# A change to a kernel

A Trainium2 kernel in raw Bass. Each change is traced through the code before it is run; then its result is given, and at the end why.

## The inputs

From the reference program:

~~~python
D_MODEL = 1024
BATCH = 1
SEQ = 512
DEPTH = 1
CTX_LEN = 256
GRID_W = 64
N_MIXERS = 3
CHUNK = 64
Q_BLOCK = 128
EPS = 1e-6
GDN_HEADS = 8
GDN_DK = D_MODEL // GDN_HEADS
GDN_DV = D_MODEL // GDN_HEADS
GDN_CONV = 5
GDN_IN = 2 * GDN_HEADS * GDN_DK + 2 * GDN_HEADS * GDN_DV + 4 * GDN_HEADS
MLSTM_HEADS = 8
MLSTM_DQK = D_MODEL // (2 * MLSTM_HEADS)
MLSTM_DV = D_MODEL // MLSTM_HEADS
MLSTM_IN = 2 * MLSTM_HEADS * MLSTM_DQK + 2 * MLSTM_HEADS * MLSTM_DV + 4 * MLSTM_HEADS
ATTN_HEADS = 8
ATTN_KV_HEADS = 2
ATTN_GROUP = ATTN_HEADS // ATTN_KV_HEADS
ATTN_DH = D_MODEL // ATTN_HEADS
ATTN_IN = (ATTN_HEADS + 2 * ATTN_KV_HEADS) * ATTN_DH
ROPE_THETA = 10000.0
FFN_DIM = ((8 * D_MODEL // 3 + 127) // 128) * 128
FFN_CONV = 3
F32 = jnp.float32
DEPTH_2 = 2
MEM_LEN = 256
MASK_VALUE = -1e30
TINY = 1e-30
A_HEADS = 8
A_NOPE = 64
A_ROPE = 32
A_V = 64
A_Q_RANK = 384
A_KV_RANK = 256
A_QBLOCK = 128
B_HEADS = 8
B_DK = 128
B_DV = 64
B_CHUNK = 16
C_HEADS = 8
C_KV_HEADS = 2
def setup_inputs(seed=0):
    out = dict(first_inputs(seed))
    for name, value in second_inputs(seed + 1).items():
        if name != "x":
            out[name + "_2"] = value
    return out
def setup_inputs(seed=0):
    import zlib
    import numpy as np
    out = dict(_drawn_inputs(seed))
    spreads = {}
    factors = {'c_ctx': 3.87,
     'norm1_g': 5.922,
     'norm2_g': 5.338,
     'ffn_conv_b': 8.0,
     'gdn_norm_g': 8.0,
     'a_gq_2': 8.0,
     'a_gkv_2': 8.0,
     'b_gout_2': 6.671,
     'c_sink_2': 8.0,
     'g_x_2': 8.0,
     'g_mem_2': 8.0,
     'g_ffn_2': 2.676,
     'g_final_2': 2.821}
    for name, (base, spread) in spreads.items():
        noise = np.random.default_rng([zlib.crc32(name.encode()), seed]).standard_normal(out[name].shape)
        drawn = base * np.exp(spread * noise) if base else spread * noise
        out[name] = jnp.asarray(drawn.astype(out[name].dtype))
    for name, factor in factors.items():
        out[name] = (out[name] * factor).astype(out[name].dtype)
    return out
~~~

## The kernel

This version passes the check below. Parts that the changes do not touch are left out, as marked.

~~~python
import math
import numpy as np
import concourse.mybir as mybir
F32 = mybir.dt.float32
F32R = mybir.dt.float32r
ALU = mybir.AluOpType
ACT = mybir.ActivationFunctionType
AXX = mybir.AxisListType.X
EPS = 1e-6
BL = 1024
NRAW = 4
NHI = 3
FF = 2816
WIN_COLS = {}
_o = 0
for _n, _w in (("cq", 384), ("ckv", 256), ("kr", 32), ("bq", 1024), ("bff", 1024), ("bfb", 1024), ("bi", 512),
               ("bg", 512), ("q", 512), ("k", 128), ("v", 128), ("ga", 1024), ("gb", 1024), ("gc", 1024)):
    WIN_COLS[_n] = _o
    _o += _w
def const_table():
    i = np.arange(128)
    cols = {}
    parts = []
    def add(name, a):
        cols[name] = (sum(p.shape[1] for p in parts), a.shape[1])
        parts.append(np.ascontiguousarray(a, np.float32))
# ... lines 27 to 51 left out
def level_table():
    i = np.arange(128)
    r, c = i[:, None], i[None, :]
    out = []
    for d in range(2):
        for b in (1, 2, 4, 8, 16, 32, 64):
            pair = (r // (2 * b)) == (c // (2 * b))
            low = pair & ((r // b) % 2 == 1) & ((c // b) % 2 == 0)
            m = low if d == 0 else low.T
            out.append(np.where(m, -1.0, 0.0))
    return np.concatenate(out, 1).astype(np.float32)
# ... lines 63 to 75 left out
def vec_specs():
    specs = [("c", 8), ("c_ctx", 8), ("b_mod", 48), ("n1", 8), ("n2", 8), ("gconv", 120), ("fconv", 66), ("fcb", 22),
             ("gng", 1), ("fin1", 8), ("dtb", 16), ("alog", 16), ("blb", 32), ("fin2", 8), ("mem_relb", 8)]
    for l in range(2):
        specs += [(f"gmix{l}", 8), (f"gq{l}", 3), (f"gkv{l}", 2), (f"gout{l}", 1), (f"gx{l}", 8), (f"gmem{l}", 8),
                  (f"gffn{l}", 8), (f"sink{l}", 8)]
    cols, o = {}, 0
    for n, w in specs:
        cols[n] = (o, w)
        o += w
    return cols, o
def pack_vectors(a):
    cols, n = vec_specs()
    out = np.zeros((128, n), np.float32)
    def put(name, v):
        o, w = cols[name]
        out[:v.shape[0], o:o + w] = v
    def fold(v):
        return np.asarray(v).reshape(-1, 128).T
# ... lines 95 to 111 left out
    for l in range(2):
# ... lines 113 to 115 left out
        put(f"gout{l}", np.tile(np.asarray(a["b_gout_2"][l]), 2)[:, None])
# ... lines 117 to 121 left out
def pack_weights(a, plan, nblk):
    out = np.zeros((nblk, 128, BL), np.float32)
    for blk, off, (name, l, r0, cols), n in plan:
        w = np.asarray(a[name])[l] if l is not None else np.asarray(a[name])
        out[blk, :, off:off + n] = (w[r0:r0 + 128] if isinstance(r0, int) else w[r0])[:, cols]
    return out
class Eng:
    def __init__(self, sem):
        self.sem, self.n, self.q, self.seen = sem, 0, [], {}
    def wait(self, *toks):
        for t in toks:
            if t is None:
                continue
            if isinstance(t, list):
                self.wait(*t)
                continue
            sem, v = t
            key = id(sem)
            if self.seen.get(key, 0) < v:
                self.seen[key] = v
                self.q.append(("w", sem, v))
    def do(self, fn, *toks):
        self.wait(*toks)
        self.n += 1
        self.q.append(["i", fn, True])
        return (self.sem, self.n)
    def quiet(self, fn, *toks):
        self.wait(*toks)
        self.q.append(["i", fn, False])
    def mark(self):
        for it in reversed(self.q):
            if it[0] == "i":
                if not it[2]:
                    it[2] = True
                    self.n += 1
                return (self.sem, self.n)
        return None
    def emit(self, e):
        for it in self.q:
            if it[0] == "w":
                e.wait_ge(it[1], it[2])
            elif it[0] == "d":
                it[1](e).then_inc(it[2], 16)
            else:
                ins = it[1](e)
                if it[2]:
                    ins.then_inc(self.sem, 1)
class Slot:
    def __init__(self, ap):
        self.ap, self.free, self.held = ap, [], False
class Ring:
    def __init__(self, slots):
        self.slots, self.i = slots, 0
    def get(self):
        while True:
            s = self.slots[self.i % len(self.slots)]
            self.i += 1
            if not s.held:
                return s
    def hold(self):
        s = self.get()
        s.held = True
        return s
class Tile:
    pass
def bc4(ap, n=4):
    p, w = ap.shape
    return ap.unsqueeze(1).broadcast_to([p, n, w])
def bcl(ap, w):
    p, n = ap.shape
    return ap.unsqueeze(2).broadcast_to([p, n, w])
class Prog:
    def __init__(self, nc, ctx, d):
        self.nc, self.ctx, self.d = nc, ctx, d
        S = lambda n: ctx.enter_context(nc.semaphore(n))
        self.pe, self.act, self.dve, self.pool, self.sp = (Eng(S(f"s_{n}")) for n in ("pe", "act", "dve", "pool", "sp"))
        self.nsb = 0
        self.base = ((nc.sbuf_base + 63) // 64) * 64
        self.banks = Ring([Slot(ctx.enter_context(nc.psum_tensor(f"ps{i}", [128, 512], F32))[:, :]) for i in range(8)])
# ... lines 201 to 203 left out
        self.n_st = 0
        self.wsem = [S(f"s_w{i}") for i in range(NRAW)]
        self.ccols, _ = const_table()
        self.vcols, self.nv = vec_specs()
        nconst = sum(w for _, w in self.ccols.values())
        o = 0
        self.CON = self.sb("con", o, [128, nconst])
        o += nconst
        self.VEC = self.sb("vec", o, [128, self.nv])
        o += self.nv
        self.MISC = o
# ... lines 215 to 220 left out
        self.RAWO = o
        o += NRAW * BL
        self.HIO = o
        o += NHI * BL
        self.WORK = o
        self.END = (nc.sbuf_usable_end - self.base) // 4
        self.raw = self.sb("wraw", self.RAWO, [128, NRAW, BL])
        self.wlo = self.sb("wlo", self.RAWO, [128, NRAW, BL], F32R)
        self.whi = self.sb("whi", self.HIO, [128, NHI, BL], F32R)
        self.x = self.sb("x", self.X, [128, 8, 512])
# ... lines 231 to 234 left out
    def sb(self, name, off, shape, dt=F32):
        self.nsb += 1
        n = 1
        for s in shape[1:]:
            n *= s
        if hasattr(self, "END"):
            assert off + n <= self.END, (name, off, n, self.END)
        t = self.nc.alloc_sbuf_tensor_at(f"{name}_{self.nsb}", shape, dt, offset=self.base + 4 * off, align_bytes=4)
        return t[tuple(slice(None) for _ in shape)]
    def con(self, name):
        o, w = self.ccols[name]
        return self.CON[:, o:o + w]
    def vec(self, name):
        o, w = self.vcols[name]
        return self.VEC[:, o:o + w]
    def all(self):
        return [self.pe.mark(), self.act.mark(), self.dve.mark(), self.pool.mark()] + self.io
    def a(self, out, in_, func, *toks, bias=0.0, scale=1.0, acc=None):
        if acc is None:
            return self.act.do(lambda e: e.activation(out, in_, func, bias=bias, scale=scale), *toks)
        return self.act.do(lambda e: e.activation(out, in_, func, bias=bias, scale=scale, accum_out=acc), *toks)
    def tt(self, eng, out, a, b, op, *toks):
        return eng.do(lambda e: e.tensor_tensor(out, a, b, op), *toks)
    def ts(self, eng, out, a, s1, op0, *toks, s2=None, op1=None):
        if op1 is None:
            return eng.do(lambda e: e.tensor_scalar(out, a, s1, None, op0), *toks)
        return eng.do(lambda e: e.tensor_scalar(out, a, s1, s2, op0, op1), *toks)
    def stt(self, out, a, s, op0, b, op1, *toks):
        return self.dve.do(lambda e: e.scalar_tensor_tensor(out=out, in0=a, scalar=s, in1=b, op0=op0, op1=op1), *toks)
    def cp(self, eng, out, a, *toks):
        if eng is self.act:
            return self.a(out, a, ACT.Copy, *toks)
        return eng.do(lambda e: e.tensor_copy(out, a), *toks)
    def mm(self, out, lhsT, rhs, start, stop, *toks, skip=False):
        self.pe.quiet(lambda e: e.matmul(out, lhsT, rhs, start=start, stop=stop, skip_group_check=skip), *toks)
    def tr(self, out, in_, *toks):
        k = in_.shape[0]
        idn = self.con("id")[0:k, 0:k]
        self.pe.quiet(lambda e: e.transpose(out, in_, idn), *toks)
    def load(self, out, in_, *toks):
        self.sp.wait(*toks)
        sem = self.ctx.enter_context(self.nc.semaphore(f"s_ld{self.n_ld}"))
        self.n_ld += 1
        self.sp.q.append(("d", lambda e: e.dma_start(out, in_), sem))
        return (sem, 16)
    def store(self, out, in_, *toks):
        self.sp.wait(*toks)
        self.sp.q.append(("d", lambda e: e.dma_start(out, in_), self.s_st))
        self.n_st += 16
        return (self.s_st, self.n_st)
    def _issue(self, b):
        s = b % NRAW
        self.sp.wait(self.pe_done.get(b - NRAW))
        dst = self.raw[:, s, :]
        self.sp.q.append(("d", lambda e: e.dma_start(dst, self.wd[b]), self.wsem[s]))
        self.dmat[b] = (self.wsem[s], 16 * (b // NRAW + 1))
    def _split(self, b):
        hi, raw, lo = self.whi[:, b % NHI, :], self.raw[:, b % NRAW, :], self.wlo[:, b % NRAW, :]
        t = self.a(hi, raw, ACT.Copy, self.dmat[b], self.pe_done.get(b - NHI))
        t2 = self.tt(self.dve, lo, raw, hi.bitcast(F32), ALU.subtract, t, self.dmat[b])
        self.splitt[b] = [t, t2]
    def take(self, key, n):
        if self.off + n > BL:
            if self.blk < 0:
                for b in range(NRAW):
                    self._issue(b)
                self._split(0)
                self._split(1)
                self.blk = 0
            else:
                self.pe_done[self.blk] = self.pe.mark()
                self.blk += 1
                self._issue(self.blk + NRAW - 1)
                self._split(self.blk + 1)
            self.off = 0
        t = Tile()
        t.hi = self.whi[:, self.blk % NHI, self.off:self.off + n]
        t.lo = self.wlo[:, self.blk % NRAW, self.off:self.off + n]
        t.toks = self.splitt[self.blk]
        self.plan.append((self.blk, self.off, key, n))
        self.off += n
        return t
    def proj(self, keys, rhs, *toks, kt=None):
        nk = len(keys)
        for k, key in enumerate(keys):
            w = self.take(key, 128)
            for out, his, los in rhs:
                self.mm(out, w.hi, his[k], k == 0, False, w.toks, *toks, kt and kt[k])
                self.mm(out, w.hi, los[k], False, False)
                self.mm(out, w.lo, his[k], False, k == nk - 1)
        return self.pe.mark()
    def projT(self, keys, n, outs, his, los, *toks, kt=None):
        nk = len(keys)
        for k, key in enumerate(keys):
            w = self.take(key, n)
            for c, (out, first) in enumerate(outs):
                h, l = his[k][:, c * 128:(c + 1) * 128], los[k][:, c * 128:(c + 1) * 128]
                self.mm(out, h, w.hi, k == 0 and first, False, w.toks, *toks, kt and kt[k], skip=True)
                self.mm(out, l, w.hi, False, False, skip=True)
                self.mm(out, h, w.lo, False, k == nk - 1, skip=True)
        return self.pe.mark()
    def rroot(self, out, tmp, src, scale, *toks):
        n = out.shape[1]
        t = self.ts(self.dve, tmp, src, scale, ALU.mult, *toks, s2=EPS, op1=ALU.add)
        return self.tt(self.pool, out, tmp, self.con("mhalf")[:, 0:n], ALU.pow, t), t
    def rms(self, *a, **kw):
        return self.finish(self.rms_steps(*a, **kw))
    def finish(self, g):
        while True:
            try:
                next(g)
            except StopIteration as e:
                return e.value
    def rms_steps(self, xs, T, D, gains, dst, sq, *toks, shifts=None, pre=None, late=None):
        P, nk, nt = self, len(xs), T // 128
        ts = [pre]
        if pre is None:
            ts = []
            for k in range(nk):
                if k % 2 == 0:
                    ts.append(P.a(sq[k], xs[k], ACT.Square, *toks))
                else:
                    ts.append(P.tt(P.dve, sq[k], xs[k], xs[k], ALU.mult, *toks))
            yield
        b = P.banks.get()
        for c in range(nt):
            for k in range(len(ts)):
                P.mm(b.ap[:, c:c + 1], sq[k][:, c * 128:(c + 1) * 128], P.con("ones")[:, 0:1], k == 0, k == len(ts) - 1,
                     ts[k], b.free)
        tp = P.pe.mark()
        sm = P.sml.get()
        r, te = P.rroot(sm.ap[:, 0:nt], sm.ap[:, 8:8 + nt], b.ap[:, 0:nt], 1.0 / D, tp, sm.free)
        b.free = [te]
        yield
        b = P.banks.get()
        for c in range(nt):
            P.mm(b.ap[:, c * 128:(c + 1) * 128], sm.ap[:, c:c + 1].broadcast_to([128, 128]), P.con("id"), True, True,
                 r, b.free)
        tp = P.pe.mark()
        sm.free = [tp]
        outs, last = [None] * nk, None
        vs = {}
        for k in range(nk + 1):
            if k < nk:
                g = gains[:, k:k + 1]
                s = None if dst[0] == "f32" else P.tmp.get()
                v = dst[1][k] if s is None else s.ap[:, 0:T]
                last = P.stt(v, xs[k], g, ALU.mult, b.ap[:, 0:T], ALU.mult, tp, s and s.free, late, *toks)
                vs[k] = s, v, last
                outs[k] = [last]
            if k == 0 or dst[0] == "f32":
                continue
            s, v, tv = vs[k - 1]
            hi, lo = dst[1][k - 1], dst[2][k - 1]
            if shifts is None:
                t1 = P.a(hi, v, ACT.Copy, tv, tp)
                t2 = P.tt(P.dve if k % 2 else P.pool, lo, v, hi.bitcast(F32), ALU.subtract, t1, tv)
            else:
                sh = shifts[:, k - 1:k]
                t1 = P.a(hi, v, ACT.Identity, tv, tp, bias=sh)
                t2 = P.stt(lo, v, sh, ALU.add, hi.bitcast(F32), ALU.subtract, t1, tv)
            s.free = [t1, t2]
            outs[k - 1] = [t1, t2]
        b.free = [last]
        return outs
    def squares(self, border, off=None):
        o = self.WORK if off is None else off
        self.acc = self.sb("acc", o, [128, 512])
        self.accs = Ring([Slot(self.sb("accs", o + 512 + 512 * i, [128, 512])) for i in range(2)])
        self.acct = None
        self.accb = border
    def square(self, j, t):
        P = self
        if j == 0:
            P.acct = P.a(P.acc, P.x[:, j, :], ACT.Square, t, P.accb)
            return
        s = P.accs.get()
        t1 = P.a(s.ap, P.x[:, j, :], ACT.Square, t, s.free, P.accb)
        P.acct = P.tt(P.dve, P.acc, P.acc, s.ap, ALU.add, t1, P.acct)
        s.free = [P.acct]
    def split(self, hi, lo, src, *toks, eng=None):
        t1 = self.a(hi, src, ACT.Copy, *toks)
        t2 = self.tt(eng or self.dve, lo, src, hi.bitcast(F32), ALU.subtract, t1, *toks)
        return [t1, t2]
    def setup(self):
        P, d = self, self.d
        t = [P.load(P.CON, d["consts"]), P.load(P.VEC, d["vecs"]), P.load(P.x, d["xT"])]
        P.lvl = P.sb("lvl", P.BIAS, [128, 14, 128])
        t.append(P.load(P.lvl, d["levels"].rearrange("p (a b) -> p a b", b=128)))
        P.t0 = t
        m = P.MISC
        P.modv = P.sb("modv", m, [128, 48, 2])
        P.gain = P.sb("gain", m + 96, [128, 4, 8])
        P.svec = P.sb("svec", m + 144, [128, 8, 2])
        P.shi = P.sb("shi", m + 160, [128, 8, 2], F32R)
        P.slo = P.sb("slo", m + 176, [128, 8, 2], F32R)
        P.lb = P.sb("lb", m + 192, [128, 2, 2, 2, 8])
        P.lbt = P.sb("lbt", m + 256, [128, 6, 16])
        P.sml = Ring([Slot(P.sb("sml", m + 384 + 64 * i, [128, 64])) for i in range(8)])
        P.ps = P.sb("pst", m + 896, [128, 256])
        for e in (P.pe, P.act, P.dve, P.pool):
            e.wait(t)
    def mod_group(self, g):
        P = self
        b = P.banks.get()
        for k in range(8):
            w = P.take(("w_mod", 0, k * 128, slice(g * 512, g * 512 + 512)), 512)
            P.mm(b.ap[0:2, :], P.shi[:, k, :], w.hi, k == 0, False, w.toks, b.free, P.t_s)
            P.mm(b.ap[0:2, :], P.slo[:, k, :], w.hi, False, False)
            P.mm(b.ap[0:2, :], P.shi[:, k, :], w.lo, False, k == 7)
        row = P.mrow.get()
        t = P.cp(P.act, row.ap, b.ap[0:2, :], P.pe.mark(), row.free)
        b.free = [t]
        yield
        b = P.banks.get()
        for c in range(4):
            P.tr(b.ap[:, 2 * c:2 * c + 2], row.ap[:, c * 128:c * 128 + 128], t, b.free)
        tp = P.pe.mark()
        row.free = [tp]
        t = P.tt(P.dve, P.modv[:, 4 * g:4 * g + 4, :], b.ap[:, 0:8].rearrange("p (c v) -> p c v", v=2),
                 bcl(P.vec("b_mod")[:, 4 * g:4 * g + 4], 2), ALU.add, tp)
        b.free = [t]
        P.t_mod = t
    def block1(self):
        P, d = self, self.d
        W = P.WORK
        P.setup()
        cc = P.VEC[:, P.vcols["c"][0]:P.vcols["c"][0] + 16].rearrange("p (v k) -> p k v", v=2)
        t = P.a(P.svec, cc, ACT.Sigmoid)
        t = P.tt(P.dve, P.svec, P.svec, cc, ALU.mult, t)
        P.t_s = P.split(P.shi, P.slo, P.svec, t)
        HHI = P.sb("hhi", W, [128, 8, 512], F32R)
        HLO = P.sb("hlo", W + 4096, [128, 8, 512], F32R)
        HSQ = P.sb("hsq", W, [128, 8, 512])
        CHI = P.sb("chi", W + 8192, [128, 8, 256], F32R)
        CLO = P.sb("clo", W + 10240, [128, 8, 256], F32R)
        CSQ = P.sb("csq", W + 8192, [128, 8, 256])
        QT = P.sb("qt", W + 12288, [128, 4, 512])
        KT = P.sb("kt", W + 14336, [128, 4, 768])
        KM = P.sb("km", W + 17408, [128, 6, 512])
        VM = P.sb("vm", W + 20480, [128, 6, 512])
        SS = P.sb("ss", W + 23552, [128, 2, 512])
        G = W + 24576
        bar = P.sb("bar", G, [128, 6, 2, 2, 8])
        beta = P.sb("beta", G + 192, [128, 6, 2, 8])
        gg = P.sb("gg", G + 288, [128, 6, 2, 8])
        tmpa = P.sb("tmpa", G + 384, [128, 6, 2, 8])
        tmpb = P.sb("tmpb", G + 480, [128, 6, 2, 8])
        ex = P.sb("ex", G + 576, [128, 3, 6, 2, 8])
        nbe = P.sb("nbe", G + 864, [128, 6, 2, 8])
        ea = P.sb("ea", G + 960, [128, 2, 8])
        U = W + 25600
        P.tmp = Ring([Slot(P.sb("tmp", U + 4096 + 512 * i, [128, 512])) for i in range(4)])
        CT = P.sb("ctxt", U, [128, 8, 256])
        OT = P.sb("ot", P.X, [128, 8, 512])
        tc = P.load(CT, d["ctxT"])
        ks = range(8)
        P.mrow = Ring([Slot(P.sb("mrow", W + 12288 + 512 * i, [2, 512])) for i in range(2)])
        tg = []
        norms = [P.rms_steps([CT[:, k, :] for k in ks], 256, 1024, P.gain[:, 1, :],
                             ("split", [CHI[:, k, :] for k in ks], [CLO[:, k, :] for k in ks]),
                             [CSQ[:, k, :] for k in ks], tc, shifts=P.modv[:, 0:8, 1], late=tg),
                 P.rms_steps([P.x[:, k, :] for k in ks], 512, 1024, P.gain[:, 0, :],
                             ("split", [HHI[:, k, :] for k in ks], [HLO[:, k, :] for k in ks]),
                             [HSQ[:, k, :] for k in ks], shifts=P.modv[:, 0:8, 0], late=tg)]
        old = None
        for j in range(4):
            g = P.mod_group(j)
            next(g)
            if old is not None:
                next(old, None)
            if j < 2:
                next(norms[1 - j])
            else:
                next(norms[3 - j])
            old = g
        next(old, None)
        g1 = P.vec("n1")
        tg += [P.stt(P.gain[:, v, :], P.modv[:, 8:16, v], 1.0, ALU.add, g1, ALU.mult, P.t_mod) for v in range(2)]
        kl, kc = (P.finish(g) for g in norms[::-1])
        lat = ([HHI[:, k, :] for k in ks], [HLO[:, k, :] for k in ks])
        ctx = ([CHI[:, k, :] for k in ks], [CLO[:, k, :] for k in ks])
        th = [kl, kc]
        kt = [kl[k] + kc[k] for k in ks]
        hi6 = lambda n, k: (CHI[:, k, n * 128:n * 128 + 128], CLO[:, k, n * 128:n * 128 + 128]) if n < 2 else (
            HHI[:, k, (n - 2) * 128:(n - 1) * 128], HLO[:, k, (n - 2) * 128:(n - 1) * 128])
        def steps():
            b = P.banks.get()
            for k in ks:
                w = P.take(("gdn_w_in", 0, k * 128, slice(4096, 4128)), 32)
                for n in range(6):
                    h, l = hi6(n, k)
                    o = b.ap[:, n * 32:n * 32 + 32]
                    P.mm(o, h, w.hi, k == 0 and n == 0, False, w.toks, b.free, th, skip=True)
                    P.mm(o, l, w.hi, False, False, skip=True)
                    P.mm(o, h, w.lo, False, k == 7, skip=True)
            t = P.cp(P.dve, bar.rearrange("p a b c d -> p (a b c d)"), b.ap[:, 0:192], P.pe.mark())
            b.free = [t]
            dtb = P.vec("dtb").rearrange("p (a b) -> p a b", a=2)
            alog = P.vec("alog").rearrange("p (a b) -> p a b", a=2)
            te = P.a(ea, alog, ACT.Exp)
            tb, ta = [], []
            for n in range(6):
                tb.append(P.a(beta[:, n], bar[:, n, :, 0, :], ACT.Sigmoid, t))
                ta.append(P.tt(P.dve, tmpa[:, n], bar[:, n, :, 1, :], dtb, ALU.add, t))
            fl = lambda x: x.rearrange("p a b c -> p (a b c)")
            t1 = P.ts(P.dve, fl(tmpb), fl(tmpa), -1.0, ALU.mult, ta)
            t1 = P.tt(P.dve, fl(tmpb), fl(tmpb), fl(tmpa), ALU.min, t1)
            t1 = P.a(fl(tmpb), fl(tmpb), ACT.Exp, t1)
            t1 = P.a(fl(tmpb), fl(tmpb), ACT.Ln, t1, bias=P.con("ones")[:, 0:1])
            t1 = P.stt(fl(tmpa), fl(tmpa), 0.0, ALU.max, fl(tmpb), ALU.add, t1)
            tg = [P.stt(gg[:, n], tmpa[:, n], -1.0, ALU.mult, ea, ALU.mult, t1, te) for n in range(6)]
            b = P.banks.get()
            bv = b.ap[:, 0:288].rearrange("p (k n d h) -> p k n d h", k=3, n=6, d=2)
            for kind in range(3):
                for n in range(6):
                    for dd in range(2):
                        m = (("inc1", "inc0"), ("str0", "str1"), ("ones", "ones"))[kind][dd]
                        P.mm(bv[:, kind, n, dd, :], P.con(m), gg[:, n, dd, :], True, True, tg, b.free)
            t = P.a(ex.rearrange("p k n d h -> p (k n d h)"), b.ap[:, 0:288], ACT.Exp, P.pe.mark())
            b.free = [t]
            return [P.stt(fl(nbe), fl(ex[:, 0]), -1.0, ALU.mult, fl(beta), ALU.mult, t, tb), t]
        def wkey(col):
            return [("gdn_w_in", 0, k * 128, slice(col, col + 128)) for k in ks]
        P.mrow = Ring([Slot(P.sb("mrow", U + 5432 + 512 * i, [2, 512])) for i in range(2)])
        def mods():
            for j in range(4, 12):
                yield from P.mod_group(j)
        mod_steps = mods()
        for hg in range(2):
# ... lines 565 to 571 left out
            def chunk(kind, i, hg=hg, zb=zb, ac=ac, sg=sg, border=border):
                c = {"q": 0, "k": 8, "v": 16}[kind] + hg * 4 + i
                bl = P.banks.get()
                rhs = [(bl.ap, *lat)]
                if kind != "q":
                    bc = P.banks.get()
                    rhs.append((bc.ap[:, 0:256], *ctx))
                    tp = P.proj(wkey(c * 128), rhs, bl.free, bc.free, kt=kt)
                else:
                    tp = P.proj(wkey(c * 128), rhs, bl.free, kt=kl)
                next(mod_steps, None)
                z = zb.get()
                t1 = P.cp(P.act, z.ap[:, 262:774], bl.ap, tp, z.free)
                bl.free = [t1]
                off, n = 260, 512
                if kind != "q":
                    t1 = P.cp(P.act, z.ap[:, 2:258], bc.ap[:, 0:256], tp)
                    bc.free = [t1]
                    off, n = 0, 772
                a, s = ac.get(), sg.get()
# ... lines 592 to 643 left out
            def tr6(dst, i, src, toks):
                for m0, mn in ((0, 4), (4, 2)):
                    b = P.banks.get()
                    for m in range(mn):
                        P.tr(b.ap[:, m * 128:m * 128 + 128], src(m0 + m), toks, b.free)
                    t = P.cp(P.act, dst[:, m0:m0 + mn, i * 128:i * 128 + 128],
                             b.ap[:, 0:mn * 128].rearrange("p (a b) -> p a b", b=128), P.pe.mark())
                    b.free = [t]
            live = []
            for kind, i in [(k, i) for k in "qkv" for i in range(4)]:
                g = chunk(kind, i)
                next(g)
                live = [x for x in live if next(x, 0) is None] + [g]
                if (hg, kind, i) == (0, "q", 3):
                    t_dec = steps()
            while live:
                live = [x for x in live if next(x, 0) is None]
            self.gdn_scan(hg, U, QT, KT, KM, VM, SS, gg, beta, ex, nbe, OT, t_dec)
        border = P.all()
        tx = None
        YHI = P.sb("yhi", W + 12288, [128, 8, 512], F32R)
        YLO = P.sb("ylo", W + 16384, [128, 8, 512], F32R)
        SQ = P.sb("osq", U, [128, 8, 512])
# ... lines 667 to 670 left out
        ts = [P.a(SQ[:, h, :], OT[:, h, :], ACT.Square, border) if h % 2 else
              P.tt(P.dve, SQ[:, h, :], OT[:, h, :], OT[:, h, :], ALU.mult, border) for h in ks]
        for h in ks:
            for c in range(4):
# ... lines 675 to 678 left out
        b.free = [te]
# ... lines 680 to 700 left out
        sm.free = [P.pe.mark()]
# ... lines 702 to 711 left out
        tg = P.stt(P.gain[:, 2, :], P.modv[:, 32:40, 0], 1.0, ALU.add, P.vec("n2"), ALU.mult, P.t_mod)
        P.tmp = Ring([Slot(P.sb("tmp", W + 8192 + 512 * i, [128, 512])) for i in range(3)])
        FH = P.sb("fh", W, [128, 8, 512], F32R)
        FL = P.sb("fl", W + 4096, [128, 8, 512], F32R)
        kt = P.rms([P.x[:, k, :] for k in ks], 512, 1024, P.gain[:, 2, :],
                   ("split", [FH[:, k, :] for k in ks], [FL[:, k, :] for k in ks]),
                   [P.acc], border, tg, shifts=P.modv[:, 24:32, 0], pre=P.acct)
        hh = ([FH[:, k, :] for k in ks], [FL[:, k, :] for k in ks])
        th = [x for y in kt for x in y]
        GH = P.sb("gh", W + 9728, [128, 11, 512], F32R)
        GL = P.sb("gl", W + 15360, [128, 11, 512], F32R)
# ... lines 723 to 768 left out
    def norm_x(self, gain, pre=True):
        P, W = self, self.WORK
        border = P.all()
        xs = [P.x[:, k, :] for k in range(8)]
        t = P.rms(xs, 512, 1024, P.vec(gain), ("f32", xs), [P.acc], border, pre=P.acct)
        P.squares(border, W + 1536)
        for j in range(8):
            P.square(j, t[j])
    def gdn_scan(self, hg, U, QT, KT, KM, VM, SS, gg, beta, ex, nbe, OT, t_dec):
        P = self
        sl = [[P.sb(f"u{d}{i}", U + (d * 8 + i) * 512, [128, 512]) for i in range(8)] for d in range(2)]
        v4 = lambda ap: ap.rearrange("p (a b) -> p a b", b=128)
        H = lambda ap, h: ap[:, h * 128:h * 128 + 128]
# ... lines 782 to 785 left out
        for s in range(6):
# ... lines 787 to 790 left out
            GU, ED, EQ, PP, AT, XX, YY, PT = ([sl[d][i] for d in range(2)] for i in range(8))
            AA, VV, RR, VN, VD, BV = GU, ED, GU, PP, AT, XX
# ... lines 793 to 865 left out
            for d in range(2):
                n = ns[d]
                S = SS[:, d, :]
# ... lines 869 to 912 left out
    def block2(self):
        P, W = self, self.WORK
        border = P.all()
        OH = P.sb("oh", W + 4096, [128, 512])
        LN = P.sb("ln", W + 4608, [8, 512])
# ... lines 918 to 921 left out
        b.free = [t]
        line = P.nc.dram_tensor("bias_lines", (8, 128, 512), F32, kind="Internal").ap()
        t = P.store(line, LN.unsqueeze(1).broadcast_to([8, 128, 512]), t)
        P.io = [t]
        P.bias = P.sb("bias", P.BIAS, [128, 8, 384])
        rows = line.rearrange("h i x -> h (i x)")[:, 127:127 + 128 * 511]
        P.t_bias = P.load(P.bias, rows.rearrange("h (i x) -> i h x", x=511)[:, :, 0:384], t, border)
        bl = P.vec("blb").rearrange("p (d l h) -> p d l h", d=2, l=2)
        L = [P.lbt[:, i, :].rearrange("p (d h) -> p d h", d=2) for i in range(6)]
# ... lines 931 to 943 left out
        P.t_lb = [P.ts(P.dve, P.lb[:, 1, l], P.lb[:, 0, l], -1.0, ALU.mult, t, t3, s2=1.0, op1=ALU.add) for l in range(2)]
# ... lines 945 to 947 left out
    def win(self, l, name, i):
        o = WIN_COLS[name] + i * 128
        return [("w_in_2", l, k * 128, slice(o, o + 128)) for k in range(8)]
    def layer(self, l):
        P, W = self, self.WORK
        ks = range(8)
        P.HH = P.sb("hh", W, [128, 8, 512], F32R)
        P.HL = P.sb("hl", W + 4096, [128, 8, 512], F32R)
        P.h = ([P.HH[:, k, :] for k in ks], [P.HL[:, k, :] for k in ks])
        P.norm_h(f"gmix{l}")
        Y = {}
# ... lines 959 to 971 left out
    def norm_h(self, gain):
        P, W = self, self.WORK
        border = P.all()
        P.tmp = Ring([Slot(P.sb("tmp", W + 20480 + 512 * i, [128, 512])) for i in range(4)])
        P.kt = P.rms([P.x[:, k, :] for k in range(8)], 512, 1024, P.vec(gain), ("split", *P.h), [P.acc], border, pre=P.acct)
        P.t_h = [x for y in P.kt for x in y]
    def soft_exp(self, p, s, c, scale, sm, tok, *more, extra=None):
        P = self
        mx, ng, su = (sm[:, 8 * i + c:8 * i + c + 1] for i in range(3))
        t = P.dve.do(lambda e: e.reduce_max(mx, s, AXX), tok, *more)
        if extra is not None:
            t = P.ts(P.dve, ng, mx, extra, ALU.max, t, s2=-scale, op1=ALU.mult)
        else:
            t = P.ts(P.dve, ng, mx, -scale, ALU.mult, t)
        return P.a(p, s, ACT.Exp, t, bias=ng, scale=scale, acc=su)
    def soft_norm(self, ps, sm, te, extra=None):
        P, n = self, len(ps)
        ng, su, re = (sm[:, 8 * i:8 * i + n] for i in range(1, 4))
        t = te
        if extra is not None:
            t = P.a(re, ng, ACT.Exp, te, bias=extra)
            t = P.tt(P.dve, su, su, re, ALU.add, t)
        t = P.dve.do(lambda e: e.reciprocal(re, su), t)
        return [P.ts(P.pool if c % 2 else P.dve, ps[c], ps[c], re[:, c:c + 1], ALU.mult, t, te[c]) for c in range(n)]
    def heads(self, gs):
        old = None
        for g in list(gs) + [None]:
            for step in range(2):
                if g is not None:
                    next(g)
                if old is not None:
                    next(old, None)
            old = g
    def mla(self, l, Y):
        P, W = self, self.WORK
        border = P.all()
        M = W + 20480
        CQ = P.sb("cq", M, [128, 3, 512])
        CK = P.sb("ck", M + 1536, [128, 2, 512])
        QH = P.sb("cqh", M + 2560, [128, 3, 512], F32R)
        QL = P.sb("cql", M + 4096, [128, 3, 512], F32R)
        KH = P.sb("ckh", M + 5632, [128, 2, 512], F32R)
        KL = P.sb("ckl", M + 6656, [128, 2, 512], F32R)
        Q = P.sb("q", M + 7680, [128, 8, 512])
        KR = P.sb("kr", M + 11776, [128, 512])
        P.tmp = Ring([Slot(P.sb("tmp", M + 12288 + 512 * i, [128, 512])) for i in range(2)])
        KK = P.sb("kk", W + 12288, [128, 8, 512])
        V = P.sb("v", W + 16384, [128, 4, 512])
        rope = P.con("rope")
        def evac(bank, out, tp):
            t = P.cp(P.act, out, bank.ap, tp, border)
            bank.free = [t]
            return t
# ... lines 1025 to 1043 left out
        def roped(out, bank, tp, *toks):
            s = P.tmp.get()
            t1 = P.tt(P.dve, s.ap[64:96, :], bank.ap[96:128, :], rope[96:128, :], ALU.mult, tp, s.free, border)
            t2 = P.tt(P.dve, out, bank.ap[64:96, :], rope[64:96, :], ALU.mult, tp, border, *toks)
            t = P.tt(P.dve, out, out, s.ap[64:96, :], ALU.add, t1, t2)
            s.free = [t]
            return t
        trk = roped(KR[64:96, :], bkr, tkr)
        bkr.free = [trk]
# ... lines 1053 to 1067 left out
        tp = P.projT([("a_wukv_2", l, k * 128, cols) for k in range(2)], 512, [(b.ap, True) for b in vb],
                     [KH[:, k, :] for k in range(2)], [KL[:, k, :] for k in range(2)], [b.free for b in vb], kt=tkv)
# ... lines 1070 to 1081 left out
        after = P.pe.mark()
# ... lines 1083 to 1120 left out
        P.heads(head(h) for h in range(8))
    def hgrn(self, l, Y):
        P, W = self, self.WORK
        border = P.all()
        M = W + 16384
        O = P.sb("ob", W + 12288, [128, 4, 512])
        VT = P.sb("vt", M, [128, 4, 512])
        VX = P.sb("vx", M + 2048, [128, 4, 64, 8])
# ... lines 1129 to 1143 left out
        to = [None] * 4
        def values():
            vb = [P.banks.get() for _ in range(4)]
            o = WIN_COLS["bi"]
            tp = P.projT([("w_in_2", l, k * 128, slice(o, o + 512)) for k in ks8], 512, [(b.ap, True) for b in vb],
                         P.h[0], P.h[1], [b.free for b in vb], kt=P.kt)
            tv = []
            for c, b in enumerate(vb):
                t = P.cp(P.act, VT[:, c, :], b.ap, tp, border)
                b.free = [t]
                tv.append(t)
            return tv
        def spread(h):
            return [P.tt(P.pool, VX[:, c], bcl(VT[:, c, h * 64:h * 64 + 64], 8), bc4(P.con("blk"), 64), ALU.mult,
                         tv, xf[0]) for c in range(4)]
# ... lines 1159 to 1171 left out
        def gates(i):
            u, b, tp = units[i], units[i].b, units[i].tp
            A, B = u.ab.ap
            u.ta = P.a(A, b.ap, ACT.Sigmoid, tp, u.ab.free, border)
            u.tb = P.a(B, b.ap, ACT.Sigmoid, tp, scale=-1.0)
            b.free = [u.ta, u.tb]
        def logs(i):
            u, (h, dd) = units[i], divmod(i, 2)
            A, C = u.ab.ap[0], u.cd.ap[0]
            lb, ml = P.lb[:, 0, l, dd, h:h + 1], P.lb[:, 1, l, dd, h:h + 1]
            t = P.ts(P.dve, A, A, ml, ALU.mult, u.ta, P.t_lb, s2=lb, op1=ALU.add)
            t1 = P.ts(P.dve, C, A, 1e-30, ALU.max, t, u.cd.free, border, s2=C2, op1=ALU.mult)
            t1 = P.ts(P.dve, C, C, 1.0, ALU.min, t1)
            t = P.ts(P.dve, A, A, 1.0 / C2, ALU.max, t)
            u.tl = [t, t1]
        def lns(i):
            u = units[i]
            A, C = u.ab.ap[0], u.cd.ap[0]
            u.tl = [P.a(C, C, ACT.Ln, u.tl), P.a(A, A, ACT.Ln, u.tl)]
# ... lines 1191 to 1210 left out
        def keys(i):
            u, (h, dd) = units[i], divmod(i, 2)
            B, ml = u.ab.ap[1], P.lb[:, 1, l, dd, h:h + 1]
            u.tki = P.stt(u.e.ap, B, ml, ALU.mult, u.e.ap, ALU.mult, u.te, u.tb)
            u.tke = P.stt(u.f.ap, B, ml, ALU.mult, u.f.ap, ALU.mult, u.tf, u.tb)
# ... lines 1216 to 1251 left out
        def running(i):
            u = units[i]
            v, r, tu = u.u.ap, u.r, u.tu
            u.ts = P.dve.do(lambda e: e.tensor_tensor_scan(v[:, r], d0.ap[:, r], v[:, r], 0.0, ALU.mult, ALU.add), tu)
            d0.free = [u.ts]
        def outputs(i):
            u, (h, dd) = units[i], divmod(i, 2)
            A, B = u.ab.ap
# ... lines 1260 to 1279 left out
        tg = []
        def gate(i):
            b = P.banks.get()
            tp = P.proj(P.win(l, "bg", i), [(b.ap, *P.h)], b.free, kt=P.kt)
            t = P.a(G4[:, i, :], b.ap, ACT.Sigmoid, tp, units[12 + i // 2].ab.free)
            t = P.tt(P.dve, G4[:, i, :], b.ap, G4[:, i, :], ALU.mult, t)
            b.free = [t]
            tg.append(t)
# ... lines 1288 to 1317 left out
        SQ = P.sb("hsq", M, [128, 4, 512])
# ... lines 1319 to 1328 left out
        b.free = [te]
# ... lines 1330 to 1332 left out
        sm.free = tx
# ... lines 1334 to 1343 left out
    def window(self, l, Y):
        P, W = self, self.WORK
        border = P.all()
        M = W + 20480
        Q = P.sb("wq", M, [128, 4, 512])
        K = P.sb("wk", M + 2048, [128, 512])
        V = P.sb("wv", M + 2560, [128, 4, 128])
# ... lines 1351 to 1362 left out
        tp = P.proj(P.win(l, "k", 0), [(b.ap, *P.h)], b.free, kt=P.kt)
        tk = P.cp(P.act, K, b.ap, tp, border)
        b.free = [tk]
        b = P.banks.get()
        o = WIN_COLS["v"]
        tp = P.projT([("w_in_2", l, k * 128, slice(o, o + 128)) for k in ks8], 128,
                     [(b.ap[:, c * 128:c * 128 + 128], c == 0) for c in range(4)], P.h[0], P.h[1], b.free, kt=P.kt)
        tv = P.cp(P.act, V.rearrange("p a b -> p (a b)"), b.ap, tp, border)
        b.free = [tv]
# ... lines 1372 to 1420 left out
        P.heads(head(c, e) for c in range(4) for e in range(2))
    def merge(self, l, Y):
        P, W = self, self.WORK
        border = P.all()
        M = W + 20480
        MH = P.sb("mh", M, [128, 8, 512], F32R)
        ML = P.sb("ml", M + 4096, [128, 8, 512], F32R)
# ... lines 1428 to 1454 left out
    def out(self, l, name, YH, YL, ty, nk=8, r0=0, last=True):
        P = self
        P.squares(P.pe.mark())
        for j in ks8:
            b = P.banks.get()
            tp = P.proj([(name, l, (r0 + k) * 128, slice(j * 128, j * 128 + 128)) for k in range(nk)],
                        [(b.ap, [YH[:, k, :] for k in range(nk)], [YL[:, k, :] for k in range(nk)])], b.free, ty)
            t = P.tt(P.dve, P.x[:, j, :], P.x[:, j, :], b.ap, ALU.add, tp, P.t_h)
            b.free = [t]
            if last:
                P.square(j, t)
    def cross(self, l):
        P, W = self, self.WORK
        border = P.all()
        B = W + 8192
        Q = P.sb("xq", B, [128, 8, 512])
        MH = P.sb("xmh", B + 4096, [128, 8, 256], F32R)
        ML = P.sb("xml", B + 6144, [128, 8, 256], F32R)
        K = P.sb("xk", B + 8192, [128, 8, 256])
        V = P.sb("xv", B + 10240, [128, 2, 1024])
        OH = P.sb("xoh", B + 12288, [128, 8, 512], F32R)
        OL = P.sb("xol", B + 16384, [128, 8, 512], F32R)
        R = B + 20480
        MF = P.sb("xmf", R, [128, 8, 256])
        MS = P.sb("xms", R + 2048, [128, 8, 256])
        pr = Ring([Slot(P.sb("xp", R + 1024 * i, [128, 4, 256])) for i in range(2)])
        qr = Ring([Slot(P.sb("xt", R + 2048 + 1024 * i, [128, 2, 512])) for i in range(2)])
        P.tmp = Ring([Slot(P.sb("tmp", R + 4096 + 512 * i, [128, 512])) for i in range(2)])
        tm = P.load(MF, P.d["memT"], border)
        tq = []
        for j in ks8:
# ... lines 1486 to 1513 left out
        def head(h):
# ... lines 1515 to 1529 left out
            for m in range(2):
                b = P.banks.get()
                for c in range(4):
                    P.tr(b.ap[:, c * 128:c * 128 + 128], p.ap[:, c, m * 128:m * 128 + 128], tps, b.free)
                t = P.cp(P.act if m else P.dve, q.ap[:, m, :], b.ap, P.pe.mark(), q.free, tn)
                b.free = [t]
# ... lines 1536 to 1547 left out
        P.heads(head(h) for h in range(4))
        P.out(l, "x_wo_2", OH, OL, ty)
    def swiglu(self, l):
        P, W = self, self.WORK
        border = P.all()
        GH = P.sb("gh", W + 8192, [128, 11, 512], F32R)
        GL = P.sb("gl", W + 13824, [128, 11, 512], F32R)
# ... lines 1555 to 1557 left out
        for half in range(2):
            tg = []
            wfree = P.all()
            for f in range(11):
# ... lines 1562 to 1570 left out
                t = P.tt(P.dve, v.ap, s.ap, b3.ap, ALU.mult, tp, t, v.free, border)
                b3.free = [t]
                s.free = [t]
                t2 = P.split(GH[:, f, :], GL[:, f, :], v.ap, t, wfree, eng=P.pool)
                v.free = t2
                tg += t2
            P.out(l, "f_w2_2", GH, GL, tg, 11, half * 11, half == 1)
ks8 = range(8)
def build(nc, ctx, d, stop=None):
    P = Prog(nc, ctx, d)
    if stop == 3:
        P.setup()
        P.squares(None)
        for j in range(8):
            P.square(j, None)
    else:
        P.block1()
    if stop != 1:
        try:
            P.block2()
        except StopIteration:
            pass
    P.store(d["out"], P.x, P.all())
    P.sp.wait((P.s_st, P.n_st))
    P.sp.wait([(s, 16 * len([b for b in P.dmat if b % NRAW == i])) for i, s in enumerate(P.wsem)])
    nblk = max(P.dmat) + 1
    P.wd = nc.dram_tensor("weights", (nblk, 128, BL), F32, kind="ExternalInput").ap()
    block = ctx.enter_context(nc.Block())
    block.sync(P.sp.emit)
    block.scalar(P.act.emit)
# ... lines 1601 to 1604 left out
def feat(v):
    v = np.asarray(v)
    return np.ascontiguousarray(v.T.reshape(8, 128, v.shape[0]).transpose(1, 0, 2).reshape(128, -1))
def prepare(nc, ctx, inputs, stop=None):
    arrays = {
        "consts": const_table()[1], "levels": level_table(), "buckets": bucket_table(), "vecs": pack_vectors(inputs),
        "xT": feat(inputs["x"][0]), "ctxT": feat(inputs["ctx"][0]), "memT": feat(inputs["mem_2"][0]),
    }
    d = {n: nc.dram_tensor(n, v.shape, F32, kind="ExternalInput").ap() for n, v in arrays.items()}
    for n, t in (("xT", 512), ("ctxT", 256), ("memT", 256)):
        d[n] = d[n].rearrange("p (k t) -> p k t", t=t)
    d["out"] = nc.dram_tensor("out", (128, 8, 512), F32, kind="ExternalOutput").ap()
    if stop == 4:
        d["halt"], stop = True, 3
    plan, nblk = build(nc, ctx, d, stop)
    arrays["weights"] = pack_weights(inputs, plan, nblk)
    return arrays
def kernel(**inputs):
    from contextlib import ExitStack
    import concourse.bacc as bacc
    from concourse.bass_utils import run_bass_kernel_spmd
    nc = bacc.Bacc("TRN2", target_bir_lowering=False, num_devices=1)
    with ExitStack() as ctx:
        arrays = prepare(nc, ctx, inputs)
    r = run_bass_kernel_spmd(nc, [arrays], core_ids=[0])
    out = r.results[0]["out"]
    return np.ascontiguousarray(out.transpose(2, 1, 0).reshape(1, 512, 1024))
~~~

## The check

Each version is built for the chip and then run in the instruction-level simulator with its race detector on. The run must end, and the outputs must be finite and agree with the reference within bounds. A version can fail by a data race, a semaphore race, a deadlock, NaN or inf, wrong values, a read of memory that it has not written, or a refusal by the build. The simulator fills memory that was never written with NaN and refuses most reads of bytes that still belong to an earlier tile.

## Change 1, to the kernel above

~~~diff
--- before.py
+++ after.py
@@ -296,8 +296,6 @@
     def take(self, key, n):
         if self.off + n > BL:
             if self.blk < 0:
-                for b in range(NRAW):
-                    self._issue(b)
                 self._split(0)
                 self._split(1)
                 self.blk = 0
@@ -416,12 +414,13 @@
         t1 = self.a(hi, src, ACT.Copy, *toks)
         t2 = self.tt(eng or self.dve, lo, src, hi.bitcast(F32), ALU.subtract, t1, *toks)
         return [t1, t2]
-    def setup(self):
+    def setup(self, ct=None):
         P, d = self, self.d
-        t = [P.load(P.CON, d["consts"]), P.load(P.VEC, d["vecs"]), P.load(P.x, d["xT"])]
         P.lvl = P.sb("lvl", P.BIAS, [128, 14, 128])
-        t.append(P.load(P.lvl, d["levels"].rearrange("p (a b) -> p a b", b=128)))
-        P.t0 = t
+        t = [P.load(P.VEC, d["vecs"])]
+        for b in range(NRAW):
+            P._issue(b)
+        t.append(P.load(P.CON, d["consts"]))
         m = P.MISC
         P.modv = P.sb("modv", m, [128, 48, 2])
         P.gain = P.sb("gain", m + 96, [128, 4, 8])
@@ -434,6 +433,10 @@
         P.ps = P.sb("pst", m + 896, [128, 256])
         for e in (P.pe, P.act, P.dve, P.pool):
             e.wait(t)
+        if ct is not None:
+            P.t_ct = P.load(ct, d["ctxT"])
+        P.t_x = P.load(P.x, d["xT"])
+        P.t_lvl = P.load(P.lvl, d["levels"].rearrange("p (a b) -> p a b", b=128))
     def mod_group(self, g):
         P = self
         b = P.banks.get()
@@ -458,7 +461,8 @@
     def block1(self):
         P, d = self, self.d
         W = P.WORK
-        P.setup()
+        CT = P.sb("ctxt", W + 25600, [128, 8, 256])
+        P.setup(CT)
         cc = P.VEC[:, P.vcols["c"][0]:P.vcols["c"][0] + 16].rearrange("p (v k) -> p k v", v=2)
         t = P.a(P.svec, cc, ACT.Sigmoid)
         t = P.tt(P.dve, P.svec, P.svec, cc, ALU.mult, t)
@@ -485,18 +489,16 @@
         ea = P.sb("ea", G + 960, [128, 2, 8])
         U = W + 25600
         P.tmp = Ring([Slot(P.sb("tmp", U + 4096 + 512 * i, [128, 512])) for i in range(4)])
-        CT = P.sb("ctxt", U, [128, 8, 256])
         OT = P.sb("ot", P.X, [128, 8, 512])
-        tc = P.load(CT, d["ctxT"])
         ks = range(8)
         P.mrow = Ring([Slot(P.sb("mrow", W + 12288 + 512 * i, [2, 512])) for i in range(2)])
         tg = []
         norms = [P.rms_steps([CT[:, k, :] for k in ks], 256, 1024, P.gain[:, 1, :],
                              ("split", [CHI[:, k, :] for k in ks], [CLO[:, k, :] for k in ks]),
-                             [CSQ[:, k, :] for k in ks], tc, shifts=P.modv[:, 0:8, 1], late=tg),
+                             [CSQ[:, k, :] for k in ks], P.t_ct, shifts=P.modv[:, 0:8, 1], late=tg),
                  P.rms_steps([P.x[:, k, :] for k in ks], 512, 1024, P.gain[:, 0, :],
                              ("split", [HHI[:, k, :] for k in ks], [HLO[:, k, :] for k in ks]),
-                             [HSQ[:, k, :] for k in ks], shifts=P.modv[:, 0:8, 0], late=tg)]
+                             [HSQ[:, k, :] for k in ks], P.t_x, shifts=P.modv[:, 0:8, 0], late=tg)]
         old = None
         for j in range(4):
             g = P.mod_group(j)
@@ -511,6 +513,8 @@
         next(old, None)
         g1 = P.vec("n1")
         tg += [P.stt(P.gain[:, v, :], P.modv[:, 8:16, v], 1.0, ALU.add, g1, ALU.mult, P.t_mod) for v in range(2)]
+        for e in (P.pe, P.act, P.dve, P.pool):
+            e.wait(P.t_x, P.t_lvl)
         kl, kc = (P.finish(g) for g in norms[::-1])
         lat = ([HHI[:, k, :] for k in ks], [HLO[:, k, :] for k in ks])
         ctx = ([CHI[:, k, :] for k in ks], [CLO[:, k, :] for k in ks])
@@ -519,15 +523,20 @@
         hi6 = lambda n, k: (CHI[:, k, n * 128:n * 128 + 128], CLO[:, k, n * 128:n * 128 + 128]) if n < 2 else (
             HHI[:, k, (n - 2) * 128:(n - 1) * 128], HLO[:, k, (n - 2) * 128:(n - 1) * 128])
         def steps():
-            b = P.banks.get()
+            bl, bc = P.banks.get(), P.banks.get()
             for k in ks:
                 w = P.take(("gdn_w_in", 0, k * 128, slice(4096, 4128)), 32)
-                for n in range(6):
-                    h, l = hi6(n, k)
-                    o = b.ap[:, n * 32:n * 32 + 32]
-                    P.mm(o, h, w.hi, k == 0 and n == 0, False, w.toks, b.free, th, skip=True)
-                    P.mm(o, l, w.hi, False, False, skip=True)
-                    P.mm(o, h, w.lo, False, k == 7, skip=True)
+                for out, (his, los) in ((bl.ap[0:32, :], lat), (bc.ap[0:32, 0:256], ctx)):
+                    P.mm(out, w.hi, his[k], k == 0, False, w.toks, bl.free, bc.free, kt[k])
+                    P.mm(out, w.hi, los[k], False, False)
+                    P.mm(out, w.lo, his[k], False, k == 7)
+            tp = P.pe.mark()
+            row = P.sb("barow", U + 6456, [32, 768])
+            t = [P.cp(P.act, row[:, 0:256], bc.ap[0:32, 0:256], tp), P.cp(P.dve, row[:, 256:768], bl.ap[0:32, :], tp)]
+            bl.free = bc.free = t
+            b = P.banks.get()
+            for n in range(6):
+                P.tr(b.ap[:, n * 32:n * 32 + 32], row[:, n * 128:n * 128 + 128], t, b.free)
             t = P.cp(P.dve, bar.rearrange("p a b c d -> p (a b c d)"), b.ap[:, 0:192], P.pe.mark())
             b.free = [t]
             dtb = P.vec("dtb").rearrange("p (a b) -> p a b", a=2)
@@ -1580,9 +1589,9 @@
     P = Prog(nc, ctx, d)
     if stop == 3:
         P.setup()
-        P.squares(None)
+        P.squares(P.t_lvl)
         for j in range(8):
-            P.square(j, None)
+            P.square(j, [P.t_x, P.t_lvl])
     else:
         P.block1()
     if stop != 1:
~~~

### Trace

1. The hunks in order.
- `take`: the four first `_issue(b)` calls are removed; `_split(0)` and `_split(1)` stay.
- `setup`: the SP order becomes VEC, weight blocks 0..3 (`wsem[0..3]`), CON. `t` holds only VEC and CON.
- `setup` end: loads of `ct`, `P.x`, `P.lvl` follow, with tokens `t_ct`, `t_x`, `t_lvl`.
- `block1`: `CT` is allocated earlier at `W + 25600`; the old `CT` and `tc` go.
- `norms`: the context norm takes `P.t_ct`; the latent norm gains `P.t_x`.
- After `tg +=`: four engines wait on `t_x` and `t_lvl`.
- `steps`: two banks `bl`, `bc`, outputs [32,512] and [32,256], a new SBUF tensor `barow` [32,768] at `U + 6456`, two copies, six transposes into a third bank.
- `build`: the `stop == 3` path only; `kernel` passes `stop=None`.

2. Weight DMAs. Does `_issue` work from `setup`? It waits on `self.pe_done.get(b - NRAW)`, None for b = 0..3, and sets `dmat[b] = (wsem[s], 16)`. `self.wd` is read inside a lambda at emit time, after `P.wd` is set in `build`. The first `take` calls `_split(0)`, whose copy waits `self.dmat[b]`. Block 1 issues block 4 into slot 0 after `pe_done[0]`, value 32. The removed loop carried no wait beyond those. `pe_done` and `dmat` are created in left-out lines of `__init__`, which run before `setup`. The values on `wsem` are unchanged.

3. Loads that left the global wait. Each `load` makes its own semaphore and returns `(sem, 16)`, so no count is shared. Who reads x first? In `rms_steps`: `P.a(sq[k], xs[k], ACT.Square, *toks)` on ACT, the DVE square and the final `P.stt(..., late, *toks)`; all carry `toks`, now `P.t_x`. CT is read at the same lines with `P.t_ct`. `W + 25600` equals `U`, so the address is the old one. `P.lvl` is read in `gdn_scan` (left out), traced after the new `e.wait(P.t_x, P.t_lvl)` on all four engines. `mod_group` reads CON and VEC, both still in `t`. SP waits for nothing in these loads, so no cycle arises.

4. Matmul groups. For k = 0 the first matmul into `bl.ap[0:32, :]` has `start` True, as has the first into `bc.ap[0:32, 0:256]`; they are different banks. The Trainium skill, page "PSUM — Partial Sum Buffer", states that a first matmul clears the bits of the bank holding its output only, so the interleaved groups leave each other alone. Stop comes at k = 7 on the third matmul of each. Stationary `w.hi` is [128,32], moving [128,512] or [128,256], all F32R; the output is 32 partitions from partition 0 and at most 512 fp32 columns. Waits: `w.toks`, `bl.free`, `bc.free`, `kt[k]` = `kl[k] + kc[k]`, covering hi and lo of both.

5. Are `bl` and `bc` idle when fetched? `steps()` runs at `(0, "q", 3)` after `next(g)` and one step of the live generators. In `chunk` the printed lines set `bl.free = [t1]` before the left-out part. In `mod_group` the bank is freed before the `yield`, and the second bank is fetched and freed in one step. `steps` now draws four banks instead of two, which shifts the ring by two for all later code; `get()` always returns a slot with its `free` list. Whether `chunk` holds a bank across a yield is in left-out lines 592 to 643 and cannot be judged.

6. Evacuation. ACT reads `bc`, DVE reads `bl`: two banks, no collision, both after `tp`. `bl.free = bc.free = t` lists both tokens. The destinations `row[:, 0:256]` and `row[:, 256:768]` are disjoint.

7. Values. `row` is [32 features, 768 tokens], context first. Transpose n takes `row[:, n*128:n*128+128]` ([32,128]); `tr` uses `id[0:32, 0:32]`; output [128,32] at columns 32n. n = 0, 1 are context tokens 0..255, n = 2 is latent 0..127, n = 5 is latent 384..511 at columns 160..191. This matches the old `hi6` order, so `bar` keeps its layout. The transposes wait `t` and `b.free`; nothing accumulates in that bank. The same form, with 2 partitions, is written out in `mod_group`, and fp32 in gives fp32 out.

8. Where does `barow` lie? It spans `U + 6456` to `U + 7224` words on partitions 0..31. Printed neighbours:
- `P.mrow` second ring: `U + 5432` and `U + 5944`, ending at `U + 6456`. It is adjacent, with no overlap.
- `P.tmp`: `U + 4096` to `U + 6144`, below it.
- CT: `U` to `U + 2048`.
- `zb`, `ac`, `sg`: allocated in left-out lines 565 to 571. The odd offset 5432 = 2·776 + 5·776 fits 776-wide buffers packed from `U` up to the mrow ring, but this is not printed and the verdict does not lean on it.
Space: `sl` in `gdn_scan` reaches `U + 16·512 = U + 8192`, above 7224, so the `END` assert holds.

9. Was anything at `U + 6456..7224` accessed before the new writes? The copies wait only on `tp`. Among printed tensors before the first `gdn_scan`, none covers that range, and `steps` runs once, at hg = 0. No earlier access needs ordering.

10. Reuse after. `sl[1][4]` (`U + 6144..6656`), `sl[1][5]` (to 7168) and `sl[1][6]` (to 7680) overlap `barow`; these are `AT`, `XX`, `YY` of d = 1. Is their first write ordered after the PE's reads of `row`? The chain: transposes, `P.pe.mark()` on the last one, `t = P.cp(P.dve, bar, ..., P.pe.mark())`. DVE waits there, so every later DVE instruction starts after the transposes end. ACT waits on `t` at the `beta` sigmoids, so it follows too. The Trainium skill, page "TensorE: Matmul & The Clock Gate", states that matmuls complete in program order, so a mark on the last transpose covers all six. For Pool, the waits at the head of `gdn_scan` (lines 782 to 790) are left out; it receives `t_dec`, which descends from `t` through `tb` and the `ex` activation. These slots also overlap mrow slot 1 (`U + 5944..6456`) and are written under their own names before being read as far as the printed lines show. All 768 columns of `row` are written under its name before the transposes read them.

11. Same-engine neighbours. The new ACT copy writes `row[:, 0:256]`, which no adjacent ACT instruction touches. The DVE copy writes `row[:, 256:768]`; the next DVE instruction writes `bar` from bank `b` after a PE wait. Each has a single input, from PSUM, starting at partition 0.

12. Weighing. The load reordering is closed by `P.t_x`, `P.t_ct` in `toks` and by the added four-engine wait. The new projection reproduces the old layout. The riskiest new access is the write and read of `barow`, whose bytes `gdn_scan` reuses; the line `t = P.cp(P.dve, bar..., b.ap[:, 0:192], P.pe.mark())` and the tokens derived from it close it. Remaining doubt sits in left-out allocations and the shifted bank ring. The version is expected to pass.

Verdict before the run: it passes the check (chance of passing: 77 in 100).

### Result

The version passed the check.

## Why change 1 passed

A near version read memory that it had not written, or went out of bounds:

~~~text
RuntimeError: Attempt to read data for sbuf tensor ctxt_48_96 (id: 53) accessed memory that's potentially conflicting with
  - ctxt_7_55 (line 242, 
~~~

From that version to this one:

~~~diff
--- before.py
+++ after.py
@@ -462,5 +462,6 @@
         P, d = self, self.d
         W = P.WORK
-        P.setup(P.sb("ctxt", W + 25600, [128, 8, 256]))
+        CT = P.sb("ctxt", W + 25600, [128, 8, 256])
+        P.setup(CT)
         cc = P.VEC[:, P.vcols["c"][0]:P.vcols["c"][0] + 16].rearrange("p (v k) -> p k v", v=2)
         t = P.a(P.svec, cc, ACT.Sigmoid)
@@ -489,5 +490,4 @@
         U = W + 25600
         P.tmp = Ring([Slot(P.sb("tmp", U + 4096 + 512 * i, [128, 512])) for i in range(4)])
-        CT = P.sb("ctxt", U, [128, 8, 256])
         OT = P.sb("ot", P.X, [128, 8, 512])
         ks = range(8)
~~~

The change moves the context load into `setup` (`P.t_ct = P.load(ct, d["ctxT"])`), so the tensor must exist earlier. The passing version allocates it once, with `CT = P.sb("ctxt", W + 25600, [128, 8, 256])`, passes that object to `P.setup(CT)`, and drops the later `CT = P.sb("ctxt", U, ...)`. The DMA and the `rms_steps` reads of `CT[:, k, :]` then use one tensor, ordered by `P.t_ct` in `toks`.

The near version allocated twice. `sb` makes a new tensor on each call, named `f"{name}_{self.nsb}"`. The load wrote `ctxt_7_55`, while the context norm read `ctxt_48_96`, which nothing had written under that name. `U = W + 25600`, so both cover the same 2048 words per partition. The message names this pair, though it is cut off after the first conflicting tensor. The first refused read is likely the first `ACT.Square` of the context norm.

The deciding rule comes from the message and the stated check: most reads of bytes that still belong to an earlier tensor are refused, this one among them. It is not a skill-page rule. In the near version the address was right and the reads still waited on `P.t_ct`, so a chip would likely have read correct data (not run).

The loads of `P.x` and `P.lvl`, which left the global wait, are covered by `P.t_x` in `toks` and by `e.wait(P.t_x, P.t_lvl)`.

The trace in hindsight. Step 3 decided it, partly by an insufficient reason: "the address is the old one" also holds in the failing near version. What matters is that load and reads share one `CT` object, which step 1 only notes ("the old `CT` and `tc` go").

Step 10 is false in "These slots also overlap mrow slot 1": that slot ends at `U + 6456`, so of the three only `sl[1][4]` (`U + 6144..6656`) overlaps it.

Steps 2, 3 (readers of `P.lvl`), 5, 8, 9 and 10 (Pool's waits) rested on left-out lines. The pass settles, for the simulator, the shifted bank ring, the placement of `barow` and its reuse in `gdn_scan`.

To carry over. When a load moves into another function in a kernel that places SBUF tensors at fixed offsets, check that the DMA's destination and the readers are the same allocated tensor, not two allocations at one address. An equal offset and a correct wait do not satisfy the simulator's ownership check.
